# A change to a kernel

A Trainium2 kernel in raw Bass. Each change is traced through the code before it is run; then its result is given, and at the end why.

## The inputs

From the reference program:

~~~python
D_MODEL = 1024
BATCH = 1
SEQ = 1024
DEPTH = 2
DEC_BATCH = 1
DEC_SEQ = 32
PAST_LEN = 512
CHUNK = 64
HEAD_DIM = 64
MIX_WIDTH = D_MODEL
A_WIDTH = MIX_WIDTH // 2
N_HEADS_A = A_WIDTH // HEAD_DIM
N_KV_A = 2
GROUP_A = N_HEADS_A // N_KV_A
KV_WIDTH_A = N_KV_A * HEAD_DIM
WINDOW = 128
WINDOW_CHUNKS = WINDOW // CHUNK
SWA_CACHE = min(WINDOW, PAST_LEN)
ROPE_THETA = 10000.0
R_WIDTH = MIX_WIDTH - A_WIDTH
N_HEADS_R = R_WIDTH // HEAD_DIM
DECAY_LORA = max(32, int(round(1.8 * D_MODEL ** 0.5 / 32)) * 32)
AAA_LORA = max(32, int(round(1.8 * D_MODEL ** 0.5 / 32)) * 32)
GATE_LORA = max(32, int(round(0.6 * D_MODEL ** 0.8 / 32)) * 32)
RWKV_PROJ = 3 * R_WIDTH + DECAY_LORA + AAA_LORA + GATE_LORA
GN_EPS = 6.4e-4
IN_COLS = A_WIDTH + 2 * KV_WIDTH_A + RWKV_PROJ
MEM_LEN = 256
MEM_HEADS = 4
MEM_HEAD_DIM = 128
MEM_WIDTH = MEM_HEADS * MEM_HEAD_DIM
D_FF = -(-8 * D_MODEL // (3 * 256)) * 256
RMS_EPS = 1e-6
NEG_INF = -1e30
N_NORMS = 7
~~~

The reference program's inputs, by name, type and shape:

~~~text
x_prompt: float32 [1, 1024, 1024]
mem_prompt: float32 [1, 256, 1024]
x_sample: float32 [1, 32, 1024]
cache_swa_k: float32 [2, 1, 128, 2, 64]
cache_swa_v: float32 [2, 1, 128, 2, 64]
cache_mem_k: float32 [2, 1, 256, 4, 128]
cache_mem_v: float32 [2, 1, 256, 4, 128]
state_rwkv: float32 [2, 1, 8, 64, 64]
state_shift: float32 [2, 1, 1, 1824]
norm_gains: float32 [2, 7, 1024]
w_in: float32 [2, 1024, 2592]
attn_sink: float32 [2, 8]
shift_mu: float32 [2, 1824]
rwkv_vecs: float32 [2, 6, 512]
rwkv_rk: float32 [2, 8, 64]
rwkv_w2: float32 [2, 64, 512]
rwkv_a2: float32 [2, 64, 512]
rwkv_g2: float32 [2, 160, 512]
w_out: float32 [2, 1024, 1024]
w_mem_q: float32 [2, 1024, 512]
w_mem_kv: float32 [2, 1024, 1024]
w_mem_o: float32 [2, 512, 1024]
w_gate_up: float32 [2, 1024, 5632]
w_down: float32 [2, 2816, 1024]
~~~

## The kernel

This version passes the check below. Parts that the changes do not touch are left out, as marked.

~~~python
from contextlib import ExitStack
import numpy as np
import concourse.bass as bass
from concourse import mybir
F32 = mybir.dt.float32
F32R = mybir.dt.float32r
ALU = mybir.AluOpType
ACT = mybir.ActivationFunctionType
AX = mybir.AxisListType
P = 128
D_MODEL, SEQ, DEC_SEQ, DEPTH, PAST_LEN = 1024, 1024, 32, 2, 512
T = SEQ + DEC_SEQ
# ... lines 13 to 18 left out
PAIRS = R_WIDTH // P
SPAN = 512
UNITS = SEQ // SPAN
ROW = SEQ + CHUNK
# ... lines 23 to 83 left out
def build(nc, io, ctx):
# ... lines 85 to 105 left out
    PS = ctx.enter_context(nc.psum_tensor("PS", [P, 8 * 512], F32))
# ... lines 107 to 113 left out
    def S(name):
        if name.endswith("_psum"):
            name = "product_for_vector" if name in for_vector else "product_for_scalar"
        if name not in sems:
            sems[name] = ctx.enter_context(nc.semaphore(name))
        return sems[name]
# ... lines 120 to 122 left out
    def bank(b, a=0, z=512):
# ... lines 124 to 156 left out
    def rows_of(j, a):
        return SAM[:, a, :] if j == PAIRS else MIX[:, (j % 2 * 7 + a) * ROW:(j % 2 * 7 + a + 1) * ROW]
    def kr_of(j):
        return SAM[:, 0:2, :] if j == PAIRS else MIX[:, j % 2 * 7 * ROW:(j % 2 * 7 + 2) * ROW].rearrange("p (a t) -> p a t", a=2)
    SETS = MIX[:, 0:14 * ROW].rearrange("p (a t) -> p a t", t=ROW)
    TOK = [MIX[:, 14 * ROW + u * 2560:14 * ROW + (u + 1) * 2560].rearrange("p (x a t) -> p x a t", x=4, a=5) for u in range(UNITS)]
    GBS = MIX[:, 14 * ROW + 5120:14 * ROW + 5632].rearrange("p (a t) -> p a t", a=2)
    STIN = MIX[:, 14 * ROW + 5632:14 * ROW + 5888].rearrange("p (j t) -> p j t", j=PAIRS)
    r1flat = R1[:, :, :].rearrange("p a t -> p (a t)")
    RKV = [r1flat[:, b * (T + 2):(b + 1) * (T + 2)] for b in range(3)]
    r0 = 3 * (T + 2)
    DD, DD2, NN = (r1flat[:, r0 + i * ROW:r0 + (i + 1) * ROW] for i in range(3))
    EE = r1flat[:, r0 + 3 * ROW:r0 + 3 * ROW + 17 * 65].rearrange("p (c t) -> p c t", t=65)
    by_chunk = lambda x: x.rearrange("p (c t) -> p c t", t=CHUNK)
    TWA, SG1, SG2 = (R2[:, i, :] for i in range(3))
    SEG = r2flat[:, 3 * T:3 * T + ROW]
    LTM = r2flat[:, 3 * T + ROW:3 * T + ROW + 4096].rearrange("p (a t) -> p a t", a=4)
    def gt_of(j):
        return rows_of(j, KK)[:, 0:chunk_count(j) * HEAD].rearrange("p (k t) -> p k t", t=HEAD)
    def new_of(j):
        return rows_of(j, VV)[:, 0:chunk_count(j) * HEAD].rearrange("p (k t) -> p k t", t=HEAD)
    ysq_of = lambda j: rows_of(j, KK)
    yrs_of = lambda j: rows_of(j, VV)
    ST8 = r1flat[:, r0 + 3 * ROW + 17 * 65:r0 + 3 * ROW + 17 * 65 + 512].rearrange("p (k t) -> p k t", t=HEAD)
    XX = [tflat[:, u * 1536:u * 1536 + 512].rearrange("p (g t) -> p g t", t=CHUNK) for u in range(UNITS)]
    T1 = [tflat[:, u * 1536 + 512:u * 1536 + 1024].rearrange("p (g t) -> p g t", t=CHUNK) for u in range(UNITS)]
    XT = [tflat[:, u * 1536 + 1024:u * 1536 + 1536].rearrange("p (g t) -> p g t", t=CHUNK) for u in range(UNITS)]
    PQ = [tflat[:, u * 1536:u * 1536 + 1024].rearrange("p (y t) -> p y t", t=P) for u in range(UNITS)]
    PARTS = ((0, 512), (512, SEQ), (SEQ, T))
    def units(j):
        return ((0, 2),) if j == PAIRS else ((0, 4), (1, 4))
    def chunk_count(j):
        return PAIRS if j == PAIRS else SEQ // CHUNK
    def masked_part(a, u):
        return LTM[:, a, u * 512:(u + 1) * 512].rearrange("p (g t) -> p g t", t=CHUNK)
    def blocks(tiles):
        for x in range(tiles):
            for h in range(2):
                for c in range(2):
                    yield x, h, x // 2 * 4 + h * 2 + x % 2, c, slice(c * CHUNK, (c + 1) * CHUNK), slice(h * HEAD, (h + 1) * HEAD)
    def state(j, k):
        return new_of(j)[:, 0, :] if k == 1 else ST8[:, k % 8, :]
    def tile_pairs(j):
        return [(u, x0) for u, tiles in units(j) for x0 in range(0, tiles, 2)]
    def left_bank(u):
        return 2 - 2 * u
    def right_bank(u):
        return 3 - 2 * u
# ... lines 205 to 211 stand in the diff
    PROW = AUX[:, 0:128]
    LW = AUX[:, 640:1024]
    SOUT = AUX[:, 0:256].rearrange("p (j t) -> p j t", j=PAIRS)
    SIO = [AUX[:, 384 + b * HEAD:384 + (b + 1) * HEAD] for b in range(2)]
    SHC = AUX[:, 1024:1056]
    STAGES = ((0, 384), (384, 768), (768, T))
    TILE_SLOTS = 3
    W3H, W3L = W3[:, 0:1024], W3[:, 5 * PAIRS * CHUNK:5 * PAIRS * CHUNK + 1024]
    def wh_of(i):
        return WH[:, i % TILE_SLOTS, :] if i % TILE_SLOTS < 2 else W3H
    def wl_of(i):
        return WL[:, i % TILE_SLOTS, :] if i % TILE_SLOTS < 2 else W3L
    OUT, QUERY, BACK = range(3)
    FIRST_TILE, STAGE_TILES = (0, 24, 36), 48
    def tile_no(kind, c, n):
        return FIRST_TILE[kind] + (c * 8 + n, c * 4 + n, c * 4 + n // 2)[kind]
    def stage_bank(kind, c, n):
        return 6 + n % 2
    def part_span(c):
        return slice(*STAGES[c])
    def stage_len(c):
        return STAGES[c][1] - STAGES[c][0]
    SUMS = [tflat[:, a:a + stage_len(c)] for c, a in enumerate((0, 384, 2 * T + 768))]
    SQ = [tflat[:, 1280 + s * 384:1664 + s * 384] for s in range(2)]
    RMS = [tflat[:, 2 * T + s * 384:2 * T + s * 384 + 384] for s in range(2)]
    cross = MIX[:, 16 * T:20 * T]
    CKT = cross[:, 0:1024].rearrange("p (h k) -> p h k", h=4)
    CP = cross[:, 1024:2048].rearrange("p (h k) -> p h k", h=4)
    CPT = cross[:, 2048:3072].rearrange("p (h k q) -> p h k q", h=4, k=2)
    CKR = [cross[:, 2048:3072].rearrange("p (x n) -> p x n", x=4), R2[:, 4:8, 384:640]]
    CV = [cross[:, 3072:4096].rearrange("p (x n) -> p x n", x=4), R2[:, 4:8, 768:1024]]
    CQ = tflat[:, 768:1280].rearrange("p (h q) -> p h q", h=4)
    def quarter(x, kt, h):
        return x[:, 2 * kt + h // 2, h % 2 * P:h % 2 * P + P]
    QTILES = [(t * P, P) for t in range(TILES)] + [(SEQ, DEC_SEQ)]
    MEMT = r2flat[:, 2 * T:2 * T + DB * MEM].rearrange("p (b t) -> p b t", b=DB)
    DOWN_BANKS = [6, 7, 0, 1, 2, 3, 4, 5]
    FIRST_RAW, RAW_BLOCKS = 10, 3 * PAIRS
    RAW_GROUPS = RAW_BLOCKS * CH
# ... lines 251 to 511 left out
    def _(e):
# ... lines 513 to 577 left out
        with e.Fori(0, DEPTH) as l:
# ... lines 579 to 753 left out
            def level_right(j, s):
                for u, tiles in units(j):
                    a, b = left_bank(u), right_bank(u)
                    if s > 0:
                        returned(b)
                    returned(a)
                    if s < LEVELS - 1:
                        take(a)
                        for x, h, g, c, r, p in blocks(tiles):
                            at = a * 512 + g * CHUNK
                            ins = e.matmul(PS[r, at:at + CHUNK], XT[u][r, g, :], T1[u][r, g, :], start=True, stop=True)
                        ins.then_inc(S("chain_for_vector"), 1)
                    take(b)
                    for x, h, g, c, r, p in blocks(tiles):
                        at = b * 512 + g * CHUNK
                        ins = e.matmul(PS[r, at:at + CHUNK], T1[u][r, g, :], XT[u][r, g, :], start=True, stop=True)
                    ins.then_inc(S("chain_for_vector"), 1)
# ... lines 771 to 883 left out
            def variances(j):
                n = min(512, chunk_count(j) * CHUNK)
                for u, _ in units(j):
                    e.wait_ge(S("ysq_ready"), 1)
                    e.sem_inc(S("ysq_ready"), -1)
                    take(7 - u)
                    e.matmul(bank(7 - u, 0, n), cst(C_BDM), ysq_of(j)[:, u * 512:u * 512 + n], start=True, stop=True).then_inc(S("chain_for_scalar"), 1)
            def prepare(j, *groups):
                for n in groups if j < PAIRS else ():
                    which, a, z, b = part_of(j, n)
                    if n == 0:
                        e.wait_ge(S("lw_full"), 64)
                        e.sem_inc(S("lw_full"), -64)
                    elif n in (9, 12):
                        ready = "ksq_ready" if n == 9 else "rkp_ready"
                        e.wait_ge(S(ready), 1)
                        e.sem_inc(S(ready), -1)
                    take(b)
                    out = bank(b, 0, z - a)
                    if which < 2:
                        p = slice(which * 64, which * 64 + 64)
                        e.matmul(out, LW[p, 0:P], TWA[p, a:z], start=True, stop=True).then_inc(S("z_out"), 1)
                    elif which == 2:
                        e.matmul(out, LW[:, P:2 * P], SG1[:, a:z], start=True, stop=False)
                        e.matmul(out, LW[0:32, 2 * P:3 * P], SG2[0:32, a:z], start=False, stop=True).then_inc(S("z_out"), 1)
                    else:
                        e.matmul(out, cst(C_BD), (NN if which == 3 else DD2)[:, a:z], start=True, stop=True).then_inc(S("sums_for_vector"), 1)
            def pair(j):
                if j < PAIRS:
                    e.wait_ge(S("set_ready"), 1)
                    e.sem_inc(S("set_ready"), -1)
                else:
                    e.wait_ge(S("sam_ready"), 1)
                    e.sem_inc(S("sam_ready"), -1)
                last, ahead = j - 1, j + 1
                k = 1
                for n, (u, x0) in enumerate(tile_pairs(j)):
                    for q in range(4):
                        if q < 2:
                            by_token(j, u, x0 + q)
                        else:
                            if q == 2:
                                if n > 0:
                                    returned(2, 3)
                                take(2, 3)
                            scores(j, u, x0 + q - 2)
# ... lines 930 to 943 stand in the diff
                for u, tiles in units(j):
# ... lines 945 to 956 stand in the diff
                pair(j)
            sample_states()
            centred(PAIRS)
            variances(PAIRS)
            returned(4)
            for b in sorted(held):
                give(e, f"bank{b}")
            e.wait_ge(S("shc_full"), 1)
            e.sem_inc(S("shc_full"), -1)
            claim(0)
            for g in range(2):
                ins = e.matmul(PS[g * 64:g * 64 + 16, 0:P], SHC[:, g * 16:(g + 1) * 16], ident, start=True, stop=True)
            ins.then_inc(S("shc_psum"), 1)
            barrier(e, "pe")
            def part(kind, c, n):
                i, b, (a, z) = tile_no(kind, c, n), stage_bank(kind, c, n), STAGES[c]
                if kind != BACK or n % 2 == 0:
                    e.wait_ge(S(f"w_ready{i % TILE_SLOTS}"), 1)
                    e.sem_inc(S(f"w_ready{i % TILE_SLOTS}"), -1)
                if n == 0:
                    ready, count = (("h_ready", 2), ("h_ready", 4), ("ch_ready", 3))[kind]
                    e.wait_ge(S(ready), count)
                    e.sem_inc(S(ready), -count)
                kb, at = (4, n % 2 * P) if kind == BACK else (DB, 0)
                W = [x.rearrange("p (k n) -> p k n", k=kb) for x in (wh_of(i), wl_of(i))]
                claim(b)
                products(bank(b, 0, z - a), lambda k, p: W[p][:, k, at:at + P], lambda k, p: (HH, HL)[p][:, k, a:z], kb).then_inc(S("dense_psum"), 1)
            def post_stat(c):
                e.wait_ge(S("sq_sum"), 1)
                e.sem_inc(S("sq_sum"), -1)
                claim(5)
                e.matmul(bank(5, 0, stage_len(c)), mean, SUMS[c], start=True, stop=True).then_inc(S("var_psum"), 1)
            def pre_stat(c):
                e.wait_ge(S("pre_sum"), 1)
                e.sem_inc(S("pre_sum"), -1)
                claim(5)
                for b in range(2):
                    ins = e.matmul(bank(5, 0, stage_len(c)), mean, R2[:, b, part_span(c)], start=(b == 0), stop=(b == 1))
                ins.then_inc(S("var_psum"), 1)
# ... lines 996 to 1133 left out
    def _(e):
# ... lines 1135 to 1153 left out
        def inverse_root(dst, b0, eps, n=T):
            cw = CW if n == T else n
            for c in range(n // cw):
                e.wait_ge(S("var_psum"), 1)
                e.sem_inc(S("var_psum"), -1)
                e.activation(dst[:, c * cw:(c + 1) * cw], bank(b0 + c, 0, cw), ACT.Ln, bias=CST[:, eps:eps + 1]).then_inc(S("act_done"), 1)
# ... lines 1160 to 1162 left out
            e.activation(dst[:, 0:n], dst[:, 0:n], ACT.Exp, scale=-0.5).then_inc(S("rms_ready"), 1)
# ... lines 1164 to 1202 left out
        with e.Fori(0, DEPTH) as l:
# ... lines 1204 to 1259 left out
            def exps(g, n, width):
# ... lines 1261 to 1263 left out
                for q in range(4):
                    h = 4 * g + q
                    e.activation(SC[0:n, h, 0:width], SC[0:n, h, 0:width], ACT.Exp, bias=ST[0:n, at + 4 + q:at + 5 + q], scale=1.0,
                                 accum_out=ST[0:n, at + 8 + q:at + 9 + q])
                e.activation(ST[0:n, at + 12:at + 16], ST[0:n, at + 12:at + 16], ACT.Exp).then_inc(S("exp_ready"), 1)
# ... lines 1269 to 1366 left out
            def settled(ins):
                ins.then_inc(S("act_done"), 1)
                e.wait_ge(S("act_done"), 1)
                e.sem_inc(S("act_done"), -1)
            def from_psum(name):
                e.wait_ge(S(name), 1)
                e.sem_inc(S(name), -1)
            def by_token(u, x):
                from_psum("chain_for_scalar")
                copy(TOK[u][:, x, 0:4, :], bank(6 + x % 2).rearrange("p (a t) -> p a t", a=4)).then_inc(S(f"bank{6 + x % 2}"), 1)
            def identities(j):
                for u, tiles in units(j):
                    copy(XT[u][:, 0:2 * tiles, :], CST[:, C_I64:C_I64 + CHUNK].unsqueeze(1).broadcast_to([P, 2 * tiles, CHUNK])).then_inc(S("xti_ready"), 1)
            def first_inverse(j, u, tiles):
                from_psum("chain_for_scalar")
                a, b = left_bank(u), right_bank(u)
                copy(XX[u][:, 0:2 * tiles, :], bank(a, 0, tiles * P).rearrange("p (g t) -> p g t", t=CHUNK)).then_inc(S(f"bank{a}"), 1)
                from_psum("chain_for_scalar")
                copy(TOK[u][:, 0:tiles, 4, :], bank(b, 0, tiles * P).rearrange("p (x t) -> p x t", t=P)).then_inc(S(f"bank{b}"), 1)
            def level(j, s):
                for u, tiles in units(j):
                    from_psum("chain_for_scalar")
                    a = left_bank(u)
                    copy(T1[u][:, 0:2 * tiles, :], bank(a, 0, tiles * P).rearrange("p (g t) -> p g t", t=CHUNK)).then_inc(S(f"bank{a}"), 1)
            def solved(j):
                for u, tiles in units(j):
                    for half in range(tiles // 2):
                        b = 4 - 4 * u + half
                        from_psum("chain_for_scalar")
                        e.activation(PQ[u][:, half * 4:half * 4 + 4, :], bank(b).rearrange("p (y t) -> p y t", t=P), ACT.Copy, scale=-1.0).then_inc(S(f"bank{b}"), 1)
            def state_out(j):
                from_psum("so_out")
                if j < PAIRS:
                    settled(copy(SIO[j % 2], bank(6, 0, HEAD)))
                else:
                    settled(copy(SOUT, bank(6, 0, PAIRS * HEAD).rearrange("p (j t) -> p j t", j=PAIRS)))
                give(e, "bank6", "state_out")
            def outputs(j, u):
                n = min(512, chunk_count(j) * CHUNK)
                from_psum("chain_for_scalar")
                copy(rows_of(j, RR)[:, u * 512:u * 512 + n], bank(u, 0, n)).then_inc(S(f"bank{u}"), 1)
            def centred(j):
                n = min(512, chunk_count(j) * CHUNK)
# ... lines 1410 to 1423 stand in the diff
                    from_psum("z_out")
                    src, dst = bank(b, 0, z - a), (DD2, rows_of(j, BB), rows_of(j, GG))[which][:, a:z]
                    if which < 2:
                        settled(e.activation(dst, src, ACT.Sigmoid, bias=vec(RV_AT, which, j)))
                    else:
                        settled(copy(dst, src))
                    give(e, f"bank{b}")
                    if n == 2:
                        give(e, "dec_ready")
                    if n == 8:
                        give(e, "lw_free")
            def raw_row(j, b, dst):
                e.wait_ge(S(f"rkv_full{b}"), 32)
                e.sem_inc(S(f"rkv_full{b}"), -32)
                copy(RKV[b][:, SEQ + 1:SEQ + 2], vec(SH_AT, b, j))
                copy(SHC[:, 4 * b + j:4 * b + j + 17:16], RKV[b][:, SEQ:T + 2:33])
                e.activation(dst[:, SEQ:T], RKV[b][:, SEQ + 2:T + 2], ACT.Copy, scale=one_less(b, j))
                e.activation(dst[:, 0:SEQ], RKV[b][:, 1:SEQ + 1], ACT.Copy, scale=one_less(b, j)).then_inc(S("row_ready"), 1)
            def key_row(j):
                if j < PAIRS:
                    raw_row(j, 1, rows_of(j, KF))
            def key_squares(j):
                if j < PAIRS:
                    from_psum("kf_ready")
                    e.activation(NN, rows_of(j, KF), ACT.Square, scale=vec(RV_AT, 2, j)).then_inc(S("ksq_ready"), 1)
            def decays(j):
                if j < PAIRS:
                    ec = EC[:, j % 2, :]
                    from_psum("dd_ready")
                    e.activation(EE[:, :, 1:65], by_chunk(DD), ACT.Exp, scale=-DECAY)
                    e.activation(EE[:, :, 0], ST[:, 0:17], ACT.Exp, scale=DECAY)
                    e.activation(ec[:, 20:38], ec[:, 0:18], ACT.Exp, scale=-DECAY)
                    e.activation(DD, DD, ACT.Exp, scale=DECAY).then_inc(S("exp_done"), 1)
                    e.activation(DD2, rows_of(j, BB), ACT.Identity, scale=vec(RV_AT, 3, j), bias=one_less(3, j)).then_inc(S("rate_ready"), 1)
            def key_norm(j):
                if j < PAIRS:
                    from_psum("ksum_ready")
                    settled(e.activation(NN, NN, ACT.Ln))
                    e.activation(NN, NN, ACT.Exp, scale=-0.5).then_inc(S("knorm_ready"), 1)
            def query_row(j):
                if j < PAIRS:
                    if j >= 2:
                        e.wait_ge(S("y_saved"), 1)
                        e.sem_inc(S("y_saved"), -1)
                    raw_row(j, 0, rows_of(j, RR))
            def value_row(j):
                if j < PAIRS:
                    raw_row(j, 2, rows_of(j, VV))
            def sample_rows(j):
                if j >= PAIRS:
                    return
                from_psum("set_act")
                s, t = slice(j * CHUNK, (j + 1) * CHUNK), slice(SEQ, ROW)
                a = j % 2 * 7
                copy(SAM[:, :, s], SETS[:, a:a + 5, t])
                copy(GBS[:, :, s], SETS[:, a + 5:a + 7, t])
                settled(copy(SEC[:, j:j + 5:4], EC[:, j % 2, 36:38]))
                if j == PAIRS - 1:
                    give(e, "sam_ready", "sam_dve")
            def pair(j):
                last, ahead = j - 1, j + 1
                identities(j)
                key_row(ahead)
                for n, (u, x0) in enumerate(tile_pairs(j)):
                    by_token(u, x0)
                    by_token(u, x0 + 1)
                    if n < 3:
                        lora(ahead, 2 * n)
                    if n == 1 and j > 0:
                        outputs(last, 0)
                    if n < 3:
                        lora(ahead, 2 * n + 1)
                    if n == 1:
                        key_squares(ahead)
                if j > 0:
                    if j == PAIRS:
                        outputs(last, 0)
                    outputs(last, 1)
                    state_out(last)
                    centred(last)
# ... lines 1504 to 1520 stand in the diff
            give(e, "lw_free")
            from_psum("mix_clear")
            lora(0, 0, 1, 2, 3, 4, 5)
            key_row(0)
            key_squares(0)
            decays(0)
            key_norm(0)
            query_row(0)
            lora(0, 6, 7)
            value_row(0)
            lora(0, 8)
            sample_rows(0)
            for j in range(PAIRS + 1):
                pair(j)
            state_out(PAIRS)
            outputs(PAIRS, 0)
            centred(PAIRS)
            variances(PAIRS)
            e.wait_ge(S("y_saved"), 2)
            e.sem_inc(S("y_saved"), -2)
            give(e, "shc_full")
            e.wait_ge(S("shc_psum"), 1)
            e.sem_inc(S("shc_psum"), -1)
            for g in range(2):
                ins = copy(AUX[g * 64:g * 64 + 16, 256:384], PS[g * 64:g * 64 + 16, 0:P])
            ins.then_inc(S("act_done"), 1)
            e.wait_ge(S("act_done"), 1)
            e.sem_inc(S("act_done"), -1)
            give(e, "bank0", "shc_ready")
            barrier(e, "act")
            def part(kind, c, n):
                i, b, (a, z) = tile_no(kind, c, n), stage_bank(kind, c, n), STAGES[c]
                e.wait_ge(S("dense_psum"), 1)
                e.sem_inc(S("dense_psum"), -1)
                if kind != BACK or n % 2 == 1:
                    split_tile(i + TILE_SLOTS)
                copy(R2[:, n, a:z], bank(b, 0, z - a)).then_inc(S("act_done"), 1)
                e.wait_ge(S("act_done"), 1)
                e.sem_inc(S("act_done"), -1)
# ... lines 1560 to 1569 left out
            def stat(c):
# ... lines 1571 to 1573 left out
                e.activation(RMS[c % 2][:, 0:w], bank(5, 0, w), ACT.Ln, bias=CST[:, C_EPS:C_EPS + 1]).then_inc(S("act_done"), 1)
# ... lines 1575 to 1577 left out
                e.activation(RMS[c % 2][:, 0:w], RMS[c % 2][:, 0:w], ACT.Exp, scale=-0.5).then_inc(S("rms_ready"), 1)
# ... lines 1579 to 1600 left out
            def cross_exps(t):
# ... lines 1602 to 1604 left out
                for h in range(4):
                    ins = e.activation(CP[0:n, h, :], PS[0:n, h * MEM:(h + 1) * MEM], ACT.Exp, bias=ST[0:n, 4 + h:5 + h], scale=float(P) ** -0.5,
# ... lines 1607 to 1807 left out
    def _(e):
# ... lines 1809 to 1839 left out
        def normed(src, which, t, n=T):
            g = G_AT + which * DB
# ... lines 1842 to 1851 left out
        def add_normed(which):
            for b in range(DB):
                scaled(R2[:, b, :], R2[:, b, :], G_AT + which * DB + b).then_inc(S("dve_done"), 1)
# ... lines 1855 to 1889 left out
        with e.Fori(0, DEPTH) as l:
# ... lines 1891 to 2051 left out
            def settled(ins):
                ins.then_inc(S("dve_done"), 1)
                e.wait_ge(S("dve_done"), 1)
                e.sem_inc(S("dve_done"), -1)
# ... lines 2056 to 2059 left out
            def scores(j, u, x0):
# ... lines 2061 to 2065 left out
                settled(e.tensor_tensor(dst, src, mask, ALU.mult))
# ... lines 2067 to 2071 left out
            def level(j, s):
                at = C_LV + s * 2 * CHUNK
                for u, tiles in units(j):
                    n = 2 * tiles
                    for k, (x, m) in enumerate(((XX[u], at + CHUNK), (XT[u], at))):
                        if k == 1 or s < LEVELS - 1:
                            b = (left_bank, right_bank)[k](u)
                            wait_for("chain_for_vector")
                            e.copy_predicated(x[:, 0:n, :], bits(m).unsqueeze(1).broadcast_to([P, n, CHUNK]),
                                              bank(b, 0, n * CHUNK).rearrange("p (g t) -> p g t", t=CHUNK)).then_inc(S(f"bank{b}"), 1)
# ... lines 2082 to 2098 left out
                wait_for("step_out")
                e.scalar_tensor_tensor(out=state(j, k + 1), in0=PS[:, 2048:2048 + HEAD], scalar=EC[:, j % 2, 20 + k:21 + k], in1=new_of(j)[:, k, :],
                                       op0=ALU.mult, op1=ALU.add).then_inc(S("state_ready"), 1)
            def sample_states():
                spread = lambda at: SEC[:, at:at + 4].unsqueeze(2).broadcast_to([P, PAIRS, HEAD])
                wait_for("chain_for_vector")
                e.tensor_tensor(ST8[:, 0:PAIRS, :], PS[:, 2560:2560 + PAIRS * HEAD].rearrange("p (k t) -> p k t", t=HEAD), spread(4), ALU.mult).then_inc(S("bank5"), 1)
                wait_for("chain_for_vector")
                settled(e.tensor_tensor(ST8[:, PAIRS:2 * PAIRS, :], PS[:, 2048:2048 + PAIRS * HEAD].rearrange("p (k t) -> p k t", t=HEAD), spread(0), ALU.mult))
                e.tensor_tensor(ST8[:, PAIRS:2 * PAIRS, :], ST8[:, PAIRS:2 * PAIRS, :], new_of(PAIRS), ALU.add).then_inc(S("state_ready"), 1)
            def finished(j):
                y = rows_of(j, RR)
                wait_for("yrs_ready")
                if j < PAIRS:
                    for u in range(2):
                        a, z = u * 512, u * 512 + 512
                        settled(e.scalar_tensor_tensor(out=y[:, a:z], in0=bank(4 + u), scalar=vec(RV_AT, 4, j), in1=yrs_of(j)[:, a:z], op0=ALU.mult, op1=ALU.mult))
                        give(e, f"bank{4 + u}")
                    y, gg, bon = y[:, 0:SEQ], rows_of(j, GG)[:, 0:SEQ], rows_of(j, BON)[:, 0:SEQ]
                    settled(e.scalar_tensor_tensor(out=y, in0=y, scalar=vec(RV_AT, 5, j), in1=bon, op0=ALU.add, op1=ALU.add))
                else:
                    n = PAIRS * CHUNK
                    gg, bon = GBS[:, 0, :], GBS[:, 1, :]
                    settled(e.tensor_tensor(y, bank(4, 0, n), yrs_of(j)[:, 0:n], ALU.mult))
                    give(e, "bank4")
                    spread = lambda q: PRM[:, RV_AT + 4 * q:RV_AT + 4 * q + 4].unsqueeze(2).broadcast_to([P, PAIRS, CHUNK])
                    settled(e.tensor_tensor(by_chunk(y), by_chunk(y), spread(4), ALU.mult))
                    settled(e.tensor_tensor(by_chunk(y), by_chunk(y), spread(5), ALU.add))
                    settled(e.tensor_tensor(y, y, bon, ALU.add))
                e.tensor_tensor(y, y, gg, ALU.mult).then_inc(S("y_ready"), 1)
            def raw_row(j, b, dst):
                mu = vec(MU_AT, b, j)
                wait_for("row_ready")
                e.scalar_tensor_tensor(out=dst[:, SEQ:T], in0=RKV[b][:, SEQ + 1:T + 1], scalar=mu, in1=dst[:, SEQ:T], op0=ALU.mult, op1=ALU.add)
                settled(e.scalar_tensor_tensor(out=dst[:, 0:SEQ], in0=RKV[b][:, 0:SEQ], scalar=mu, in1=dst[:, 0:SEQ], op0=ALU.mult, op1=ALU.add))
                give(e, "rkv_free")
            def sums(j, *groups):
                for n in groups:
                    which, a, z, b = part_of(j, n)
                    wait_for("sums_for_vector")
# ... lines 2139 to 2145 stand in the diff
            def prepare(j, piece):
                if j >= PAIRS:
                    return
                kk, rr, bb, kf, vv, gg, bon = (rows_of(j, a) for a in range(7))
                ec = EC[:, j % 2, :]
                if piece == "key row":
                    raw_row(j, 1, kf)
                    give(e, "kf_ready")
                elif piece == "decays":
                    wait_for("dec_ready")
                    settled(e.tensor_tensor_scan(DD, SEG, DD2, 0.0, ALU.mult, ALU.add))
                    d = by_chunk(DD)
                    e.tensor_copy(ST[:, 0:16], d[:, 0:16, 31])
                    settled(e.tensor_copy(ST[:, 16:17], DD[:, SEQ + 15:SEQ + 16]))
                    e.tensor_tensor(ec[:, 16:17], DD[:, T - 1:T], ST[:, 16:17], ALU.subtract)
                    e.tensor_copy(ec[:, 17:18], ST[:, 16:17])
                    settled(e.tensor_tensor(ec[:, 0:16], d[:, 0:16, 63], ST[:, 0:16], ALU.subtract))
                    e.tensor_tensor(ec[:, 0:15], ec[:, 0:15], ST[:, 1:16], ALU.add)
                    e.tensor_tensor(d, d, ST[:, 0:17].unsqueeze(2).broadcast_to([P, 17, CHUNK]), ALU.subtract).then_inc(S("dd_ready"), 1)
                elif piece == "rate":
                    wait_for("exp_done")
                    wait_for("rate_ready")
                    settled(e.tensor_tensor(bb, bb, DD, ALU.mult))
                elif piece == "normed key":
                    wait_for("knorm_ready")
                    e.scalar_tensor_tensor(out=kk, in0=kf, scalar=vec(RV_AT, 2, j), in1=NN, op0=ALU.mult, op1=ALU.mult)
                    settled(e.tensor_tensor(kf, kf, DD2, ALU.mult))
                elif piece == "query row":
                    raw_row(j, 0, rr)
                elif piece == "bonus":
                    e.scalar_tensor_tensor(out=DD2, in0=rr, scalar=vec(RK_AT, 0, j), in1=kf, op0=ALU.mult, op1=ALU.mult).then_inc(S("rkp_ready"), 1)
                elif piece == "scaled key":
                    settled(e.tensor_tensor(bb, bb, kk, ALU.mult))
                    settled(e.tensor_tensor(by_chunk(kk), by_chunk(kk), EE[:, :, 0:64], ALU.mult))
                elif piece == "value row":
                    settled(e.tensor_tensor(kf, kf, DD, ALU.mult))
                    raw_row(j, 2, vv)
                elif piece == "scaled query":
                    sums(j, 12, 13, 14)
                    settled(e.tensor_tensor(by_chunk(rr), by_chunk(rr), EE[:, :, 1:65], ALU.mult))
                    give(e, "set_ready", "set_act")
            def key_sums(j, *groups):
                if j < PAIRS:
                    sums(j, *groups)
            def pair(j):
                last, ahead = j - 1, j + 1
                k = 1
                prepare(ahead, "key row")
                for n, (u, x0) in enumerate(tile_pairs(j)):
                    for q in range(4):
# ... lines 2196 to 2201 stand in the diff
                        step(last, k)
# ... lines 2203 to 2216 stand in the diff
                level(j, 3)
                prepare(ahead, "bonus")
                prepare(ahead, "scaled key")
                level(j, 4)
                prepare(ahead, "value row")
                prepare(ahead, "scaled query")
                if j == PAIRS:
                    wait_for("sam_dve")
                transitions(j)
            SETS_PAD = SETS[:, :, T:ROW]
            e.memset(SETS_PAD, 0.0)
            e.memset(r1flat[:, r0:r0 + 3 * ROW].rearrange("p (a t) -> p a t", t=ROW)[:, :, T:ROW], 0.0)
            e.memset(r1flat[:, 0:r0].rearrange("p (a t) -> p a t", a=3)[:, :, 0:1], 0.0)
            e.tensor_scalar(PC[:, 0:12], PRM[:, MU_AT:MU_AT + 12], -1.0, 1.0, ALU.mult, ALU.add)
            e.tensor_scalar(PC[:, 12:16], PRM[:, RV_AT + 12:RV_AT + 16], -1.0, 1.0, ALU.mult, ALU.add)
            settled(e.memset(SEG, 1.0))
            settled(e.memset(SEG[:, 0:ROW:CHUNK], 0.0))
            give(e, "rkv_free", "rkv_free", "rkv_free", "mix_clear")
            prepare(0, "key row")
            prepare(0, "decays")
            key_sums(0, 9, 10, 11)
            for piece in ("rate", "normed key", "query row", "bonus", "scaled key", "value row", "scaled query"):
                prepare(0, piece)
            for j in range(PAIRS + 1):
                pair(j)
            sample_states()
            finished(PAIRS)
            barrier(e, "dve")
            def lo_tile(i):
                if i < STAGE_TILES + 2:
                    e.wait_ge(S(f"wh_ready{i % TILE_SLOTS}"), 1)
                    e.sem_inc(S(f"wh_ready{i % TILE_SLOTS}"), -1)
                    settled(e.tensor_tensor(wl_of(i), WRAW[:, i % 2, :], wh_of(i).bitcast(F32), ALU.subtract))
                    give(e, f"w_ready{i % TILE_SLOTS}", f"w_free{i % 2}")
            def part(kind, c, n):
                if kind != BACK or n % 2 == 1:
                    lo_tile(tile_no(kind, c, n) + TILE_SLOTS)
                if kind != QUERY:
                    wait_for("sq_ready")
                    src = SQ[n % 2][:, 0:stage_len(c)]
                    settled(e.tensor_copy(SUMS[c], src) if n == 0 else e.tensor_tensor(SUMS[c], SUMS[c], src, ALU.add))
# ... lines 2258 to 2260 left out
            def gained(src, which, c, b):
                return e.scalar_tensor_tensor(out=R2[:, b, part_span(c)], in0=src[:, b, part_span(c)], scalar=PRM[:, G_AT + which * DB + b:G_AT + which * DB + b + 1],
                                              in1=RMS[c % 2][:, 0:stage_len(c)], op0=ALU.mult, op1=ALU.mult)
            def summed(which, c, *quarters):
                for q in quarters:
                    if q == 0:
                        wait_for("rms_ready")
                    gained(R2, which, c, 2 * q)
                    settled(gained(R2, which, c, 2 * q + 1))
                    r1, r2 = (x[:, 2 * q:2 * q + 2, part_span(c)] for x in (R1, R2))
                    settled(e.tensor_tensor(r1, r1, r2, ALU.add))
                    give(e, "r1_ready")
            def square_sums(c, *quarters):
                for q in quarters:
                    wait_for("r1sq_ready")
                    if q > 0:
                        acc = R2[:, 0:2, part_span(c)]
                        settled(e.tensor_tensor(acc, acc, R2[:, 2 * q:2 * q + 2, part_span(c)], ALU.add))
                    if q == 3:
                        give(e, "pre_sum")
            def normed_of(which, c, *quarters):
                for q in quarters:
                    if q == 0:
                        wait_for("rms_ready")
                    gained(R1, which, c, 2 * q)
                    gained(R1, which, c, 2 * q + 1).then_inc(S("ht_ready"), 1)
            def low_of(c, *quarters):
                for q in quarters:
                    wait_for("hh_ready")
                    b = slice(2 * q, 2 * q + 2)
                    settled(e.tensor_tensor(HL[:, b, part_span(c)], R2[:, b, part_span(c)], HH[:, b, part_span(c)].bitcast(F32), ALU.subtract))
                    give(e, "h_ready")
            def cross_max(t):
                n = QTILES[t][1]
                wait_for("cs_psum")
                settled(e.tensor_reduce(ST[0:n, 0:4], PS[0:n, 0:1024].rearrange("p (h k) -> p h k", h=4), AX.X, ALU.max))
                e.tensor_scalar(ST[0:n, 4:8], ST[0:n, 0:4], -float(P) ** -0.5, None, ALU.mult).then_inc(S("cnm_ready"), 1)
            def cross_probs(t):
                n = QTILES[t][1]
                wait_for("cexp_ready")
                settled(e.reciprocal(ST[0:n, 0:4], ST[0:n, 8:12]))
                e.tensor_tensor(CP[0:n, :, :], CP[0:n, :, :], ST[0:n, 0:4].unsqueeze(2).broadcast_to([n, 4, MEM]), ALU.mult).then_inc(S("cp_ready"), 1)
            def cross_low(t):
                i, n = QTILES[t]
                wait_for("coh_ready")
                settled(e.tensor_tensor(HL[:, 0:4, i:i + n], PS[:, 2048:2048 + 4 * n].rearrange("p (h q) -> p h q", h=4),
                                        HH[:, 0:4, i:i + n].bitcast(F32), ALU.subtract))
                give(e, "bank4", "ch_ready")
            for c in range(3):
                for half in range(2):
                    wait_for("hh_ready")
                    b = slice(4 * half, 4 * half + 4)
                    settled(e.tensor_tensor(HL[:, b, part_span(c)], R2[:, b, part_span(c)], HH[:, b, part_span(c)].bitcast(F32), ALU.subtract))
# ... lines 2314 to 2503 left out
~~~

## The check

Each version is built for the chip and then run in the instruction-level simulator with its race detector on. The run must end, and the outputs must be finite and agree with the reference within bounds. A version can fail by a data race, a semaphore race, a deadlock, NaN or inf, wrong values, a read of memory that it has not written, or a refusal by the build. The simulator fills memory that was never written with NaN and refuses most reads of bytes that still belong to an earlier tile.

## Change 1, to the kernel above

~~~diff
--- before.py
+++ after.py
@@ -205,7 +205,9 @@
     def part_of(j, n):
         which, part = divmod(n, 3)
         a, z = (PARTS if which < 3 else PARTS[0:2] + ((SEQ, ROW),))[part]
-        return which, a, z, 5 if j > 0 and n < 6 else 6 + n % 2
+        if j > 0 and (n < 6 or n in (8, 9, 11)):
+            return which, a, z, 5
+        return which, a, z, 7 if j > 0 and n == 10 else 6 + n % 2
     def vec(at, n, j):
         return PRM[:, at + 4 * n + j:at + 4 * n + j + 1]
     one_less = lambda n, j: PC[:, 4 * n + j:4 * n + j + 1]
@@ -930,14 +932,15 @@
                         if j > 0 and k < SEQ // CHUNK:
                             step(last, k)
                             k += 1
-                        if n < 3 and q % 2 == 1:
-                            prepare(ahead, 2 * n + q // 2)
+                        if q % 2 == 1 and len(tile_pairs(j)) > 1:
+                            prepare(ahead, 2 * n + q // 2 if n < 3 else 9 + q - 1)
                 if j > 0:
                     while k < SEQ // CHUNK:
                         step(last, k)
                         k += 1
                 for b in (6, 7):
                     returned(b)
+                prepare(ahead, 10)
                 if j > 0:
                     last_state(last)
                     centred(last)
@@ -945,12 +948,13 @@
                     first_inverse(j, u, tiles)
                 for s in range(LEVELS):
                     level_left(j, s)
+                    prepare(ahead, *((), (), (7,), (), (12,))[s])
+                    level_right(j, s)
                     if s == 0 and j > 0:
                         variances(last)
-                    prepare(ahead, *((), (11,), (), (8,), (12, 13))[s])
-                    level_right(j, s)
-                    prepare(ahead, *((9, 10), (), (6, 7), (), (14,))[s])
+                    prepare(ahead, *((), (6,), (8,), (), (13,))[s])
                 solved(j)
+                prepare(ahead, 14)
                 transitions(j)
             prepare(0, 0, 1, 2, 3, 4, 5, 9, 10, 11, 6, 7, 8, 12, 13, 14)
             for j in range(PAIRS + 1):
@@ -1410,14 +1414,19 @@
                 for u, _ in units(j):
                     from_psum("chain_for_scalar")
                     e.activation(ysq_of(j)[:, u * 512:u * 512 + n], bank(4 + u, 0, n), ACT.Square).then_inc(S("ysq_ready"), 1)
-            def variances(j):
+            def variances(j, ahead=PAIRS):
                 n = min(512, chunk_count(j) * CHUNK)
                 for u, _ in units(j):
                     from_psum("chain_for_scalar")
                     settled(e.activation(yrs_of(j)[:, u * 512:u * 512 + n], bank(7 - u, 0, n), ACT.Ln, bias=CST[:, C_EPS + 1:C_EPS + 2]))
                     give(e, f"bank{7 - u}")
                 n *= len(units(j))
+                if ahead < PAIRS:
+                    from_psum("ksum_ready")
+                    settled(e.activation(NN, NN, ACT.Ln))
                 e.activation(yrs_of(j)[:, 0:n], yrs_of(j)[:, 0:n], ACT.Exp, scale=-0.5).then_inc(S("yrs_ready"), 1)
+                if ahead < PAIRS:
+                    e.activation(NN, NN, ACT.Exp, scale=-0.5).then_inc(S("knorm_ready"), 1)
             def lora(j, *groups):
                 for n in groups if j < PAIRS else ():
                     which, a, z, b = part_of(j, n)
@@ -1504,17 +1513,17 @@
                 for u, tiles in units(j):
                     first_inverse(j, u, tiles)
                 level(j, 0)
-                if j > 0:
-                    variances(last)
                 decays(ahead)
                 level(j, 1)
+                if j > 0:
+                    variances(last, ahead)
+                else:
+                    key_norm(ahead)
                 level(j, 2)
-                key_norm(ahead)
                 query_row(ahead)
                 level(j, 3)
-                lora(ahead, 6, 7)
+                lora(ahead, 6, 7, 8)
                 value_row(ahead)
-                lora(ahead, 8)
                 level(j, 4)
                 solved(j)
                 sample_rows(ahead)
@@ -2139,7 +2148,7 @@
                     if which == 3:
                         settled(e.tensor_scalar(NN[:, a:z], bank(b, 0, z - a), 1e-24, None, ALU.max))
                         give(e, f"bank{b}")
-                        if z == ROW:
+                        if n == (10 if j > 0 else 11):
                             give(e, "ksum_ready")
                     else:
                         e.tensor_tensor(rows_of(j, BON)[:, a:z], rows_of(j, VV)[:, a:z], bank(b, 0, z - a), ALU.mult).then_inc(S(f"bank{b}"), 1)
@@ -2196,6 +2205,8 @@
                         if j > 0 and k < SEQ // CHUNK:
                             step(last, k)
                             k += 1
+                        if (n, q) == (3, 1):
+                            key_sums(ahead, 9)
                     scores(j, u, x0)
                 if j > 0:
                     while k < SEQ // CHUNK:
@@ -2203,14 +2214,13 @@
                         k += 1
                 for u, tiles in units(j):
                     first_inverse(j, u, tiles)
+                key_sums(ahead, 11, 10)
                 prepare(ahead, "decays")
                 level(j, 0)
+                prepare(ahead, "rate")
+                level(j, 1)
                 if j > 0:
                     finished(last)
-                key_sums(ahead, 9, 10)
-                level(j, 1)
-                key_sums(ahead, 11)
-                prepare(ahead, "rate")
                 level(j, 2)
                 prepare(ahead, "normed key")
                 prepare(ahead, "query row")
~~~

### Trace

1. The hunks in order.
- `part_of`: for j > 0, groups 8, 9 and 11 move to bank 5, and group 10 to bank 7.
- PE `pair`: groups 9 and 11 are issued in tile pair n = 3, at q = 1 and q = 3. Group 10 follows `returned(6)` and `returned(7)`.
- PE levels: `variances(last)` moves from before to after `level_right(j, 0)`. Groups 6, 7, 8, 12, 13 and 14 are re-spaced.
- ACT `variances`: gains `ahead`, waits `ksum_ready`, and does Ln and Exp on `NN`.
- ACT `pair`: `variances` moves from after `level(j, 0)` to after `level(j, 1)`. `key_norm` is called there only for j = 0, and `lora` takes 6, 7, 8 together.
- DVE `sums`: `ksum_ready` is given at n == 10 for j > 0.
- DVE `pair`: `key_sums(ahead, 9)` at (3, 1), then 11 and 10 after `first_inverse`. `rate` and `finished` move.

2. Group order on `sums_for_vector`. For ahead = 1, the PE expression `2 * n + q // 2 if n < 3 else 9 + q - 1` gives 0, 1 for n = 0; 2, 3 for n = 1; 4, 5 for n = 2; 9 and 11 for n = 3. Then comes `prepare(ahead, 10)`. DVE takes 9, then 11, 10. The orders agree. In `sums`, `n == (10 if j > 0 else 11)` fires on the last of the three; for `prepare(0, ...)` the order 9, 10, 11 ends on 11. This closes.

3. Group 9 needs `ksq_ready`. ACT gives it in `key_squares(ahead)` at n = 1, after DVE's `kf_ready`. PE waits for it at n = 3, so nothing circles. DVE's writes to `NN` after group 9 cover 0:512, while matmuls 11 and 10 read SEQ:ROW and 512:1024. They are disjoint.

4. Does bank 5 circle? Group 11 holds it until DVE reaches `key_sums(ahead, 11, 10)`. ACT's centred loop reads `bank(4 + u, 0, n)`, so PE's `centred(last)`, issued after group 10, needs bank 5 free. DVE first passes its own `first_inverse`, whose body is left out. Whether that body waits on PE work issued after `centred(last)` cannot be read, so this stays an open possibility and no finding rests on it.

5. Order on `z_out`. PE issues 0 to 5 within tile pairs 0 to 2, then 6 after level 1, and 7 and 8 in level 2. ACT takes `lora(ahead, 2 * n)` and `2 * n + 1`, then `lora(ahead, 6, 7, 8)`. The sequence matches. Group 8 in bank 5 needs DVE's `finished(last)` to give bank 5, which now follows DVE `level(j, 1)`. PE reaches group 8 after `level_right(j, 2)`, which comes later. This closes.

6. `ksum_ready` inside ACT `variances`: it is given by DVE before `decays`, so it does not depend on the later `yrs_ready`. For j = 0, `key_norm(1)` takes it; for j = 1 and 2, `variances(last, ahead)` does. For j = 3 and 4, `ahead < PAIRS` is false and DVE's `key_sums` does nothing either. One give, one take.

7. Now `chain_for_scalar`, which carries several kinds of product. PE `variances` does `e.matmul(bank(7 - u, 0, n), ...).then_inc(S("chain_for_scalar"), 1)`, once per unit. ACT `level` does `from_psum("chain_for_scalar")`, then copies `bank(a, 0, tiles * P)` with a = 2, 0 into `T1[u]`. The body of `level_left` is left out, but it must supply that product and increment: `level_right` increments only `chain_for_vector`, and ACT `level` has no other wait.

8. The order before the change, j = 1. PE: `level_left(0)`, `variances(0)`, `level_right(0)`, `level_left(1)`. ACT: `level(1, 0)`, `variances(last)`, `decays`, `level(1, 1)`. Both read L0, V, L1.

9. The order after the change, j = 1. PE: `level_left(j, 0)`, `level_right(j, 0)`, then `if s == 0 and j > 0: variances(last)`, then `level_left(j, 1)`. The sequence of increments is L0, L0, V, V, L1, L1. ACT: `level(j, 0)`, `decays(ahead)`, `level(j, 1)`, `variances(last, ahead)`. The sequence of waits is L0, L0, L1, L1, V, V. After the first two are consumed, the value is 0. V for u = 0 raises it to 1, and that meets ACT's wait for L1 of u = 0. V for u = 1 meets the second.

10. Could something else hold ACT back until L1 is done? `decays` waits on `dd_ready`, which DVE gives before its `level(j, 0)`, so it says nothing of L1. V itself needs only `ysq_ready`, from ACT's `centred(last)` before `first_inverse`, and free banks 7 and 6. Nothing else stands between `decays` and the copy. The wait orders ACT after V, not after L1, and the Trainium skill's PSUM page says engines touching one bank need a guard by semaphore.

11. What ACT then touches: it reads bank 2 for u = 0. PE's `level_right(j, 0)` left a product there for DVE's `copy_predicated` into `XX`, and PE's `level_left(j, 1)` writes the level 1 product there next. No edge orders ACT's copy against that PE write. DVE's read of bank 2 at level 0 is also unordered against ACT's read, and the same page counts two reads by different engines on one bank and quadrant as a collision.

12. The consequence on the bank semaphore: ACT's early copy increments `bank2`, while PE may still await DVE's increment of `bank2` from level 0. A semaphore race could therefore be reported too. It follows from the same early copy.

13. Timing may hide the wrong bytes. `decays` runs four long Exps, during which PE may finish L1, so the simulated values could even come out right. The ordering is still absent, since the wait at 1 is met by V.

14. For j = 0 the branch `key_norm(ahead)` is taken and PE issues no V, so the orders agree and the first pair passes. For j = PAIRS the same inversion stands with one unit: PE has L0, V, V, L1 against ACT's L0, L1, V, V, because `variances(last)` has two units.

15. Weighing. The certain fault is the inverted order on `chain_for_scalar` from pair j = 1: ACT's level 1 copy of bank 2 is released by a variance product and is unordered with the matmuls that fill that bank. It is first met as a data race on PSUM bank 2. A semaphore race on `bank2` is the runner-up, and the open bank 5 question a weaker deadlock risk.

Verdict before the run: it fails with a data race (chance of passing: 5 in 100).

### Result

The version failed with a data race.

~~~text
PsumBankConflict: PSUM bank conflict (core 0): Activation READ(PS) and the earlier DVE READ(PS) both use PSUM bank 2, partitions 0-31, and nothing orders them: the earlier instruction is DVE instruction #413 and engine Activation is only synchronized with DVE instructions through #412.
Prior Instruction I-17143 : DVE CopyPredicated out=[dt.float32@TMP_set:[[3168, 128], [1, 512]]] in=[dt.uint32@CST_set+1216:[[2562, 128], [0, 8], [1, 64]], dt.float32@PS_set+1024:[[4096, 128], [1, 512]]]  update:S[bank2]++1
Current Instruction I-13427 : ACT TensorCopy out=[dt.float32@TMP_set+512:[[3168, 128], [1, 512]]] in=[dt.float32@PS_set+1024:[[4096, 128], [1, 512]]]  update:S[bank2]++1
~~~

## Trying a fix

Step 9 found this fault: ACT's level 1 copy is released by a variance product. ACT I-13427 reads PSUM bank 2, unordered with DVE I-17143 (#413), the level 0 CopyPredicated; `dd_ready` likely orders ACT only through #412. PE must issue its variances after level 1's left products.

~~~diff
--- before.py
+++ after.py
@@ -951,5 +951,5 @@
                     prepare(ahead, *((), (), (7,), (), (12,))[s])
                     level_right(j, s)
-                    if s == 0 and j > 0:
+                    if s == 1 and j > 0:
                         variances(last)
                     prepare(ahead, *((), (6,), (8,), (), (13,))[s])
~~~

PE now increments `chain_for_scalar` in the order L0, L1, V, L2, which is ACT's order of waits, with one unit or two. Banks 7 and 6 come back from group 10 and `state_out` beforehand, and group 6 follows the variances, so no wait should circle. DVE's `finished(last)` needs no later PE product. The risk is a second fault in the re-spaced groups, whose helper bodies are partly left out. Chance of passing: 82 in 100.

The patched version passed the check.

The pass confirms the patched order in the simulator; it was not run on a chip. The patch cures the fault and gives up only the variances' slot right after `level_right(j, 0)`: PE issues them one level later. "PE must issue" is too strong: moving ACT's `variances` before `level(j, 1)` would also match the orders, untried. "Come back from group 10" is false for j = 3 and 4, where `prepare` issues no group.

## Why change 1 failed

`chain_for_scalar` counts products without saying which one arrived, so ACT must consume them in PE's issue order; this rule comes from the code. In the kernel before the change, PE issued variances before `level_right(j, 0)` and ACT took them after `level(j, 0)`, before `level(j, 1)`, so the orders agreed.

A chip would be harmed if the accesses overlap: the Trainium skill's PSUM page lists ScalarE and VectorE reads of one bank and quadrant as `PSUM_COLLISION`. Even without an overlap, ACT could copy the product that `level_right(j, 0)` left in bank 2 in place of the level 1 product.

The trace in hindsight. Step 9 decided it. Step 11 named the reported pair, DVE's read against ACT's, though step 15 put the matmuls first.

Step 13 is false: "four long Exps". `decays` has four Exps, but two are long (17 × 64 = 1088 columns per partition for `EE[:, :, 1:65]`, and `DD` at `ROW` = 1088); the others take 17 and 18 columns.

Step 4 left bank 5 open because DVE's `first_inverse` is left out; the patched version keeps that schedule and ends, which settles it for the simulator. Step 7 inferred `level_left`'s increment, and the runs agree. Step 12's possible `bank2` race has the same cause, which the patched version removes.

To carry over. When a change moves a product that shares one counting semaphore with other products, or moves the wait that takes it, list the producer's increments and the consumer's waits in order on both engines, and check that no wait can be met before the product it guards is complete.
